# A change to a kernel

A Trainium2 kernel in Tile. Each change is traced through the code before it is run; then its result is given, and at the end why.

## The inputs

From the reference program:

~~~python
D_MODEL = 1024
BATCH = 1
SEQ = 512
DEPTH = 1
N_META = 16
D_FF = 2816
D_CONV = 512
CONV_WIDTH = 31
D_SSM = 512
SSM_GROUP = 16
N_SSM_GROUPS = D_SSM // SSM_GROUP
SSM_STATE = 64
N_BRANCHES = 2
D_IN = 2 * D_CONV + D_SSM + N_BRANCHES * D_MODEL
DT_MIN = 1e-3
DT_MAX = 1e-1
EPS = 1e-6
kernel_name = "hybrid_meta_conformer_conv_s5_gated_macaron"
~~~

The reference program's inputs, by name, type and shape:

~~~text
x: float32 [1, 512, 1024]
meta_tokens: float32 [16, 1024]
ffn1_norm: float32 [1, 1024]
ffn1_w1: float32 [1, 1024, 2816]
ffn1_w3: float32 [1, 1024, 2816]
ffn1_w2: float32 [1, 2816, 1024]
mix_norm: float32 [1, 1024]
w_in: float32 [1, 1024, 3584]
b_gate: float32 [1, 2048]
conv_dw: float32 [1, 31, 512]
conv_dw_b: float32 [1, 512]
conv_ln_g: float32 [1, 512]
conv_ln_b: float32 [1, 512]
conv_proj: float32 [1, 512, 1024]
ssm_lam_re: float32 [1, 32, 64]
ssm_lam_im: float32 [1, 32, 64]
ssm_log_dt: float32 [1, 32]
ssm_b_re: float32 [1, 32, 64, 16]
ssm_b_im: float32 [1, 32, 64, 16]
ssm_c_re: float32 [1, 32, 16, 64]
ssm_c_im: float32 [1, 32, 16, 64]
ssm_d: float32 [1, 512]
ssm_w_v: float32 [1, 512, 1024]
ssm_w_g: float32 [1, 512, 1024]
w_out: float32 [1, 1024, 1024]
ffn2_norm: float32 [1, 1024]
ffn2_w1: float32 [1, 1024, 2816]
ffn2_w3: float32 [1, 1024, 2816]
ffn2_w2: float32 [1, 2816, 1024]
final_norm: float32 [1024]
~~~

## The kernel

This version passes the check below.

~~~python
import math
from contextlib import ExitStack
import concourse.bass as bass
import concourse.tile as tile
from concourse import mybir
from concourse.masks import make_identity
from concourse._compat import with_exitstack
F32 = mybir.dt.float32
F32R = mybir.dt.float32r
I32 = mybir.dt.int32
AF = mybir.ActivationFunctionType
ALU = mybir.AluOpType
P = 128
NMETA = 16
S = 512
L = S + NMETA
D = 1024
KD = D // P
FF = 2816
CHUNKS = (8, 8, 6)
DC = 512
KC = DC // P
CW = 31
G = 32
H = 16
T = 8
C = L // T
CM = NMETA // T
CX = C - CM
HALF = L // 2
EPS = 1e-6
MAGIC = float(1.5 * 2 ** 23)
@with_exitstack
def tile_hybrid_block(
    ctx: ExitStack, tc: tile.TileContext,
    x, meta_tokens, ffn1_norm, ffn1_w1, ffn1_w3, ffn1_w2, mix_norm, w_in, b_gate,
    conv_dw, conv_dw_b, conv_ln_g, conv_ln_b, conv_proj,
    lam_re, lam_im, log_dt, b_re, b_im, c_re, c_im, d_skip, w_v, w_g, w_out,
    ffn2_norm, ffn2_w1, ffn2_w3, ffn2_w2, final_norm, out,
):
    nc = tc.nc
    x, out = x[0], out[0]
    (ffn1_norm, ffn1_w1, ffn1_w3, ffn1_w2, mix_norm, w_in, b_gate, conv_dw, conv_dw_b,
     conv_ln_g, conv_ln_b, conv_proj, lam_re, lam_im, log_dt, b_re, b_im, c_re, c_im, d_skip,
     w_v, w_g, w_out, ffn2_norm, ffn2_w1, ffn2_w3, ffn2_w2) = (
        a[0] for a in (ffn1_norm, ffn1_w1, ffn1_w3, ffn1_w2, mix_norm, w_in, b_gate, conv_dw,
                       conv_dw_b, conv_ln_g, conv_ln_b, conv_proj, lam_re, lam_im, log_dt,
                       b_re, b_im, c_re, c_im, d_skip, w_v, w_g, w_out, ffn2_norm, ffn2_w1,
                       ffn2_w3, ffn2_w2))
    V, A, PL = nc.vector, nc.scalar, nc.gpsimd
    cst = ctx.enter_context(tc.tile_pool(name="cst", bufs=1))
    hp = ctx.enter_context(tc.tile_pool(name="hp", bufs=1))
    op = ctx.enter_context(tc.tile_pool(name="op", bufs=1))
    rawp = ctx.enter_context(tc.tile_pool(name="rawp", bufs=4))
    wsp = ctx.enter_context(tc.tile_pool(name="wsp", bufs=3))
    tp = ctx.enter_context(tc.tile_pool(name="tp", bufs=2))
    rp = ctx.enter_context(tc.tile_pool(name="rp", bufs=2))
    psp = ctx.enter_context(tc.tile_pool(name="psp", bufs=3, space=bass.MemoryType.PSUM))
    psm = ctx.enter_context(tc.tile_pool(name="psm", bufs=2, space=bass.MemoryType.PSUM))
    seq = [0]
    def nm(s):
        seq[0] += 1
        return f"{s}_{seq[0]}"
    def pair():
        return psp.tile([P, 2, 512], F32, tag="pp", name=nm("pp"))
    def bank():
        return psm.tile([P, 512], F32, tag="pm", name=nm("pm"))
    def tmp():
        return tp.tile([P, L], F32, tag="t", name=nm("t"), bufs=4)
    def tmp2(tag="m", bufs=2):
        return tp.tile([P, L], F32, tag=tag, name=nm(tag), bufs=bufs)
    ident = cst.tile([P, P], F32, name="ident")
    make_identity(nc, ident)
    ones = cst.tile([P, P], F32, name="ones")
    V.memset(ones, 1.0)
    mhalf = cst.tile([P, 1], F32, name="mhalf")
    V.memset(mhalf, -0.5)
    def cols(ap, n, name):
        t = cst.tile([P, n], F32, name=name)
        A.dma_start(t, ap.rearrange("(k p) -> p k", p=P))
        return t
    h = [hp.tile([P, T, C], F32, name=f"h{k}") for k in range(KD)]
    hv = [t.rearrange("p t c -> p (t c)") for t in h]
    xh = [op.tile([P, L], F32R, tag=f"xh{k}", name=f"xh{k}") for k in range(KD)]
    xl = [op.tile([P, L], F32R, tag=f"xl{k}", name=f"xl{k}") for k in range(KD)]
    def half2(ap):
        return ap.rearrange("p (n c) -> p n c", n=2)
    def split(hi, lo, src):
        A.copy(hi, src)
        V.tensor_tensor(lo, src, hi.bitcast(F32), op=ALU.subtract)
    def load_w(ap, nk, ncol=P):
        raw = rawp.tile([P, 8 * P], F32, tag="raw", name=nm("raw"))
        n = nk * ncol
        nc.sync.dma_start(raw[:, :n].rearrange("p (k c) -> p k c", k=nk),
                          ap.rearrange("(k p) c -> p k c", p=P))
        hi = wsp.tile([P, 8 * P], F32R, tag="whi", name=nm("whi"))
        lo = wsp.tile([P, 8 * P], F32R, tag="wlo", name=nm("wlo"))
        split(hi[:, :n], lo[:, :n], raw[:, :n])
        return (hi[:, :n].rearrange("p (k c) -> p k c", k=nk),
                lo[:, :n].rearrange("p (k c) -> p k c", k=nk))
    def mm3(outs, w, mov, nk, off=0):
        wh, wl = w
        for k in range(nk):
            for j, (a, lo) in enumerate(((wh, 0), (wl, 0), (wh, 1))):
                for n, o in enumerate(outs):
                    nc.tensor.matmul(o, a[:, k, off:off + P], mov(k, n, lo),
                                     start=(k == 0 and j == 0), stop=(k == nk - 1 and j == 2))
    def operand(k, src, gcol, n):
        dh, dl = xh[k][:, :n], xl[k][:, :n]
        if len(src.shape) == 3:
            dh = dh.rearrange("p (t c) -> p t c", t=T)
            dl = dl.rearrange("p (t c) -> p t c", t=T)
        A.activation(dh, src, AF.Copy, scale=gcol)
        V.scalar_tensor_tensor(dl, src, gcol, dh.bitcast(F32), op0=ALU.mult, op1=ALU.subtract)
    class SumSq:
        def __init__(self, n):
            self.n, self.acc = n, None
        def add(self, src):
            n = self.n
            sq = tmp2("sqa", 1) if self.acc is None else tmp2("sq")
            o = sq[:, :n]
            if len(src.shape) == 3:
                o = o.rearrange("p (t c) -> p t c", t=T)
            A.activation(o, src, AF.Square)
            if self.acc is None:
                self.acc = sq
            else:
                PL.tensor_tensor(self.acc[:, :n], self.acc[:, :n], sq[:, :n], op=ALU.add)
        def rstd(self, n_mean):
            n = self.n
            nb = -(-n // P)
            ps = bank()
            rc = cst.tile([P, 2, 8], F32, tag="rc", name=nm("rc"), bufs=2)
            if n % P:
                V.memset(rc[:, 0, nb - 1:nb], 1.0)
            for b in range(nb):
                w = min(P, n - b * P)
                nc.tensor.matmul(ps[:w, b:b + 1], self.acc[:, b * P:b * P + w], ones[:, 0:1],
                                 start=True, stop=True)
                if b == n // P - 1:
                    V.tensor_scalar(rc[:, 0, :b + 1], ps[:, :b + 1], 1.0 / n_mean, EPS,
                                    op0=ALU.mult, op1=ALU.add)
                elif w < P:
                    V.tensor_scalar(rc[:w, 0, b:b + 1], ps[:w, b:b + 1], 1.0 / n_mean, EPS,
                                    op0=ALU.mult, op1=ALU.add)
            PL.tensor_tensor(rc[:, 1, :nb], rc[:, 0, :nb], mhalf.to_broadcast([P, nb]), op=ALU.pow)
            r = rp.tile([P, L], F32, tag="r", name=nm("r"))
            for b in range(nb):
                w = min(P, n - b * P)
                if b % 4 == 0:
                    ps = bank()
                nc.tensor.matmul(ps[:, (b % 4) * P:(b % 4) * P + w],
                                 rc[:w, 1, b:b + 1].to_broadcast([w, P]), ident[:w, :w],
                                 start=True, stop=True)
                if b % 4 == 3 or b == nb - 1:
                    lo = b // 4 * 512
                    m = b * P + w - lo
                    V.tensor_copy(r[:, lo:lo + m], ps[:, :m])
            return r
    def mov528(k, n, lo):
        return (xl if lo else xh)[k][:, n * HALF:(n + 1) * HALF]
    def mov512(k, n, lo):
        return (xl if lo else xh)[k][:, :S]
    def movx(k, n, lo):
        return (xl if lo else xh)[k].rearrange("p (t c) -> p t c", t=T)[:, :, CM:]
    def ffn_up(hid, w1, w3, f, r, full, hh, hl):
        cs = slice(f * P, (f + 1) * P)
        wa = load_w(w1[:, cs], KD)
        if full:
            pa = pair()
            oa = pa[:, :, :HALF]
            mm3([pa[:, 0, :HALF], pa[:, 1, :HALF]], wa, mov528, KD)
        else:
            pa = pair()
            oa = pa[:, 0, :]
            mm3([oa], wa, mov512, KD)
        wb = load_w(w3[:, cs], KD)
        if full:
            pb = pair()
            ob = pb[:, :, :HALF]
            mm3([pb[:, 0, :HALF], pb[:, 1, :HALF]], wb, mov528, KD)
        else:
            ob = pa[:, 1, :]
            mm3([ob], wb, mov512, KD)
        n = L if full else S
        vw = half2 if full else (lambda a: a)
        t1, t2 = tmp()[:, :n], tmp()[:, :n]
        rr = vw(r[:, :n])
        V.tensor_tensor(vw(t1), oa, rr, op=ALU.mult)
        A.activation(t1, t1, AF.Silu)
        V.tensor_tensor(vw(t2), ob, rr, op=ALU.mult)
        V.tensor_tensor(t2, t2, t1, op=ALU.mult)
        a = hid.tile([P, L], F32R, tag="hh", name=nm("hh"))
        b = hid.tile([P, L], F32R, tag="hl", name=nm("hl"))
        split(a[:, :n], b[:, :n], t2)
        hh.append(a)
        hl.append(b)
    GH = G * H
    kd = tc.dram_tile([H, G * (2 * T - 1) * H], F32, name="kd")
    kdv = kd.rearrange("h (g l k) -> h g l k", g=G, l=2 * T - 1)
    bd = tc.dram_tile([P, G * P], F32, name="bd")
    cd = tc.dram_tile([P, T * GH], F32, name="cd")
    ud = tc.dram_tile([DC, L], F32, name="ud")
    yd = tc.dram_tile([DC, S], F32, name="yd")
    ucol = cst.tile([P, 2, G], F32, name="ucol")
    r8 = cst.tile([P, G], F32, name="r8")
    def prepare_ssm(prep):
        sm = {}
        def small(name):
            if name not in sm:
                sm[name] = prep.tile([P, G], F32, tag="s_" + name, name="s_" + name)
            return sm[name]
        def big(tag, name):
            return prep.tile([P, GH], F32, tag=tag, name=name)
        def g3d(t):
            return t.rearrange("p (g h) -> p g h", g=G)
        sgn = small("sgn")
        V.memset(sgn[:64, 0:1], 1.0)
        V.memset(sgn[64:, 0:1], -1.0)
        sg = sgn[:, 0:1]
        nat = prep.tile([G, 3, P], F32, name="nat")
        for j in range(2):
            cs = slice(j * 64, (j + 1) * 64)
            A.dma_start(nat[:, 0, cs], lam_re)
            A.dma_start(nat[:, 1, cs], lam_im)
        ldt = prep.tile([G, 1], F32, name="ldt")
        A.dma_start(ldt, log_dt.rearrange("(g o) -> g o", o=1))
        V.memset(nat[:, 2, :], 0.0)
        V.tensor_scalar(nat[:, 2, :], nat[:, 2, :], ldt, None, op0=ALU.add)
        ps = bank()
        for j in range(3):
            nc.tensor.transpose(ps[:, j * G:(j + 1) * G], nat[:, j, :], ident[:G, :G])
        lr, li, ld = small("lr"), small("li"), small("ld")
        for j, t in enumerate((lr, li, ld)):
            V.tensor_copy(t, ps[:, j * G:(j + 1) * G])
        def ts(o, i, a, op0, b=None, op1=None):
            if op1 is None:
                V.tensor_scalar(o, i, a, None, op0=op0)
            else:
                V.tensor_scalar(o, i, a, b, op0=op0, op1=op1)
        def tt(o, a, b, op):
            V.tensor_tensor(o, a, b, op=op)
        def stt(o, a, s, b, op0, op1):
            V.scalar_tensor_tensor(o, a, s, b, op0=op0, op1=op1)
        mul, add, sub = ALU.mult, ALU.add, ALU.subtract
        nn, rr, pw = small("nn"), small("rr"), small("pw")
        ii = prep.tile([P, G], I32, name="ii")
        def exp_parts(y, em):
            ts(y, y, -87.0, ALU.max, 88.0, ALU.min)
            ts(nn, y, 1.4426950408889634, mul, MAGIC, add)
            ts(nn, nn, MAGIC, sub)
            stt(rr, nn, -0.693359375, y, mul, add)
            stt(rr, nn, 2.12194440e-4, rr, mul, add)
            cf = [1.0 / math.factorial(k) for k in range(8, 0, -1)]
            ts(em, rr, cf[0], mul)
            for c in cf[1:]:
                stt(em, em, c, rr, add, mul)
            ts(ii, nn, 127.0, add, float(2 ** 23), mul)
            V.tensor_copy(pw, ii.bitcast(F32))
        dt, ex, em, th = small("dt"), small("ex"), small("em"), small("th")
        e1 = small("e1")
        exp_parts(ld, e1)
        stt(dt, e1, 1.0, pw, add, mul)
        xx = small("xx")
        tt(xx, lr, dt, mul)
        tt(th, li, dt, mul)
        exp_parts(xx, e1)
        stt(ex, e1, 1.0, pw, add, mul)
        tt(em, e1, pw, mul)
        stt(em, pw, -1.0, em, add, add)
        ts(nn, th, 1.0 / (2 * math.pi), mul, MAGIC, add)
        ts(nn, nn, MAGIC, sub)
        stt(th, nn, -6.28125, th, mul, add)
        stt(th, nn, -1.9350051879882812e-3, th, mul, add)
        stt(th, nn, -3.0199159819567e-7, th, mul, add)
        ts(th, th, 0.5, mul)
        ts(th, th, -1.6, ALU.max, 1.6, ALU.min)
        v2, sn, cn = small("v2"), small("sn"), small("cn")
        tt(v2, th, th, mul)
        sf = [(-1) ** k / math.factorial(2 * k + 1) for k in range(7, 0, -1)]
        ts(sn, v2, sf[0], mul)
        for c in sf[1:]:
            stt(sn, sn, c, v2, add, mul)
        stt(sn, sn, 1.0, th, add, mul)
        cf = [(-1) ** k / math.factorial(2 * k) for k in range(8, 0, -1)]
        ts(cn, v2, cf[0], mul)
        for c in cf[1:]:
            stt(cn, cn, c, v2, add, mul)
        ts(cn, cn, 1.0, add)
        cm, sy, cy = small("cm"), small("sy"), small("cy")
        tt(cm, sn, sn, mul)
        ts(cm, cm, -2.0, mul)
        stt(sy, sn, 2.0, cn, mul, mul)
        ts(cy, cm, 1.0, add)
        pr = [None] + [small(f"ar{l}") for l in range(1, T + 1)]
        pi = [None] + [small(f"ai{l}") for l in range(1, T + 1)]
        tt(pr[1], ex, cy, mul)
        tt(pi[1], ex, sy, mul)
        nr, den, fr, fi, q = small("nr"), small("den"), small("fr"), small("fi"), small("q")
        tt(nr, em, cy, mul)
        tt(nr, nr, cm, add)
        tt(den, lr, lr, mul)
        tt(q, li, li, mul)
        tt(den, den, q, add)
        V.reciprocal(den, den)
        tt(fr, nr, lr, mul)
        tt(q, pi[1], li, mul)
        tt(fr, fr, q, add)
        tt(fr, fr, den, mul)
        tt(fi, pi[1], lr, mul)
        tt(q, nr, li, mul)
        tt(fi, fi, q, sub)
        tt(fi, fi, den, mul)
        def cmul(o_r, o_i, a_r, a_i, b_r, b_i):
            tt(o_r, a_r, b_r, mul)
            tt(q, a_i, b_i, mul)
            tt(o_i, a_r, b_i, mul)
            tt(den, a_i, b_r, mul)
            tt(o_r, o_r, q, sub)
            tt(o_i, o_i, den, add)
        for l in range(2, T + 1):
            cmul(pr[l], pi[l], pr[l // 2], pi[l // 2], pr[l - l // 2], pi[l - l // 2])
        tt(r8, ex, ex, mul)
        tt(r8, r8, r8, mul)
        tt(r8, r8, r8, mul)
        ts(sy, sy, sg, mul)
        tr, ti = small("nr"), small("fr2")
        cmul(tr, ti, cy, sy, cy, sy)
        cmul(cy, sy, tr, ti, tr, ti)
        cmul(ucol[:, 0, :], ucol[:, 1, :], cy, sy, cy, sy)
        def bc(t):
            return t.unsqueeze(2).to_broadcast([P, G, H])
        pb1, pb2 = big("b1", "pb1"), big("b2", "pb2")
        bre, bim = b_re.rearrange("g p h -> p g h"), b_im.rearrange("g p h -> p g h")
        A.dma_start(g3d(pb1)[:64], bre)
        A.dma_start(g3d(pb1)[64:], bim)
        A.dma_start(g3d(pb2)[:64], bim)
        A.dma_start(g3d(pb2)[64:], bre)
        ts(pb2[:64], pb2[:64], -1.0, mul)
        t1, t2 = big("b3", "bt1"), big("b4", "bt2")
        p1, p2 = big("b5", "p1"), big("b6", "p2")
        def lin(o, s1, m1, s2, m2, op, t):
            o = o if len(o.shape) == 3 else g3d(o)
            PL.tensor_tensor(g3d(t), bc(s2), g3d(m2), op=mul)
            PL.tensor_tensor(o, bc(s1), g3d(m1), op=mul)
            PL.tensor_tensor(o, o, g3d(t), op=op)
        lin(p1, fr, pb1, fi, pb2, add, t1)
        lin(p2, fr, pb2, fi, pb1, sub, t2)
        xm = prep.tile([P, G, T, H], F32, tag="q16", name="xm")
        xg = xm.rearrange("p g l h -> p g (l h)")
        V.tensor_copy(xm[:, :, 0, :], g3d(p1))
        for l in range(1, T):
            lin(xm[:, :, l, :], pr[l], p1, pi[l], p2, add, (t1, t2)[l % 2])
        cn1, cn2 = big("b1", "cn1"), big("b2", "cn2")
        n1, n2 = (t.rearrange("p (j q) -> p j q", j=4) for t in (cn1, cn2))
        cre, cim = (a.rearrange("(j g) h p -> (g h) j p", j=4) for a in (c_re, c_im))
        A.dma_start(n1[:, :, :64], cre)
        A.dma_start(n1[:, :, 64:], cim)
        A.dma_start(n2[:, :, :64], cim)
        A.dma_start(n2[:, :, 64:], cre)
        pc1, pc2 = bank(), bank()
        for j in range(4):
            nc.tensor.transpose(pc1[:, j * P:(j + 1) * P], n1[:, j, :], ident)
            nc.tensor.transpose(pc2[:, j * P:(j + 1) * P], n2[:, j, :], ident)
        q1, q2 = big("b7", "q1"), big("b8", "q2")
        V.tensor_scalar(q1, pc1, sg, None, op0=mul)
        V.tensor_scalar(q2, pc2, -1.0, None, op0=mul)
        d0, dk = small("d0"), big("b1", "dk")
        V.memset(d0, 0.0)
        A.dma_start(d0[:H, :], d_skip.rearrange("(g h) -> h g", h=H))
        PL.tensor_tensor(g3d(dk), bc(d0), ident[:, :H].unsqueeze(1).to_broadcast([P, G, H]), op=mul)
        ps = bank()
        for g in range(G):
            nc.tensor.matmul(ps[:, g * H:(g + 1) * H], xg[:, g, :], g3d(q1)[:, g, :],
                             start=True, stop=True)
        kall = big("b3", "kall")
        V.tensor_tensor(kall, ps, dk, op=add)
        zero = big("b2", "zero")
        PL.memset(zero, 0.0)
        for l in range(T - 1):
            A.dma_start(kdv[:, :, l, :], g3d(zero)[:H])
        for l in range(T):
            A.dma_start(kdv[:, :, T - 1 + l, :], g3d(kall)[l * H:(l + 1) * H])
        for q8 in range(8):
            ps = bank()
            for g in range(4):
                nc.tensor.matmul(ps[:, g * P:(g + 1) * P], xg[:, q8 * 4 + g, :], ident,
                                 start=True, stop=True)
            stg = big(("b5", "b6")[q8 % 2], nm("bst"))
            A.copy(stg, ps)
            A.dma_start(bd[:, q8 * 4 * P:(q8 + 1) * 4 * P], stg)
        cm_ = prep.tile([P, G, T, H], F32, tag="q16", name="cmat")
        for l in range(T):
            lin(cm_[:, :, l, :], pr[l + 1], q1, pi[l + 1], q2, add, (t1, t2)[l % 2])
        A.dma_start(cd, cm_.rearrange("p g l h -> p (g l h)"))
    with ExitStack() as st:
        prep = st.enter_context(tc.tile_pool(name="prep", bufs=1))
        hid = st.enter_context(tc.tile_pool(name="hid1", bufs=9))
        xta = prep.tile([P, 4, D], F32, tag="q16", name="xta")
        xt = [xta[:, k, :] for k in range(4)]
        xv = x.rearrange("(c t) d -> t c d", t=T)
        mt = prep.tile([NMETA, D], F32, name="mt")
        for k in range(4):
            for j in range(2):
                (nc.sync if j == 0 else A).dma_start(xt[k][j * 64:(j + 1) * 64, :], xv[2 * k + j])
        A.dma_start(mt, meta_tokens)
        g1 = cols(ffn1_norm, KD, "g1")
        ss = SumSq(L)
        for k in range(KD):
            ps = pair()
            ds = slice(k * P, (k + 1) * P)
            for q in range(4):
                nc.tensor.transpose(ps[:, 0, q * P:(q + 1) * P], xt[q][:, ds], ident)
            nc.tensor.transpose(ps[:, 1, :NMETA], mt[:, ds], ident[:NMETA, :NMETA])
            V.tensor_copy(h[k][:, :, CM:], ps[:, 0, :].rearrange("p (t c) -> p t c", t=T))
            V.tensor_copy(h[k][:, :, :CM].rearrange("p t c -> p c t"),
                          ps[:, 1, :NMETA].rearrange("p (c t) -> p c t", t=T))
            operand(k, hv[k], g1[:, k:k + 1], L)
            ss.add(hv[k])
        r = ss.rstd(D)
        g2 = cols(mix_norm, KD, "g2")
        g3 = cols(ffn2_norm, KD, "g3")
        bg = cols(b_gate, 2 * KD, "bg")
        dwb = cols(conv_dw_b, KC, "dwb")
        lng = cols(conv_ln_g, KC, "lng")
        lnb = cols(conv_ln_b, KC, "lnb")
        dwn = prep.tile([CW, DC], F32, name="dwn")
        A.dma_start(dwn, conv_dw)
        dwt = cst.tile([P, KC, CW], F32, name="dwt")
        ps = bank()
        for i in range(KC):
            nc.tensor.transpose(ps[:, i * CW:(i + 1) * CW], dwn[:, i * P:(i + 1) * P],
                                ident[:CW, :CW])
        V.tensor_copy(dwt.rearrange("p k w -> p (k w)"), ps[:, :KC * CW])
        f0 = 0
        ssn = SumSq(L)
        for ci, nf in enumerate(CHUNKS):
            hh, hl = [], []
            for f in range(f0, f0 + nf):
                ffn_up(hid, ffn1_w1, ffn1_w3, f, r, True, hh, hl)
            if ci == 0:
                prepare_ssm(prep)
            last = ci == len(CHUNKS) - 1
            for k in range(KD):
                w = load_w(ffn1_w2[f0 * P:(f0 + nf) * P, k * P:(k + 1) * P], nf)
                ps = pair()
                mm3([ps[:, 0, :HALF], ps[:, 1, :HALF]], w,
                    lambda q, n, lo: (hl if lo else hh)[q][:, n * HALF:(n + 1) * HALF], nf)
                V.scalar_tensor_tensor(half2(hv[k]), ps[:, :, :HALF], 0.5, half2(hv[k]),
                                       op0=ALU.mult, op1=ALU.add)
                if last:
                    operand(k, hv[k], g2[:, k:k + 1], L)
                    ssn.add(hv[k])
            f0 += nf
        r = ssn.rstd(D)
    with ExitStack() as st:
        mx = st.enter_context(tc.tile_pool(name="mx", bufs=1))
        sp = st.enter_context(tc.tile_pool(name="sp", bufs=2))
        rh = half2(r)
        rx = r.rearrange("p (t c) -> p t c", t=T)[:, :, CM:]
        def win(col):
            return load_w(w_in[:, col * P:(col + 1) * P], KD)
        def t8(ap):
            return ap.rearrange("p (t c) -> p t c", t=T)
        def proj(col):
            w = win(col)
            ps = pair()
            mm3([ps[:, 0, :HALF], ps[:, 1, :HALF]], w, mov528, KD)
            return ps[:, :, :HALF]
        sa, sz, ub = {}, {}, {}
        et = []
        def ssm_tables(i):
            e = mx.tile([P, 2, 8, C], F32, tag=f"e{i}", name=f"e{i}")
            cur = sp.tile([P, 2, 8], F32, tag="cur", name=nm("cur"))
            ec, es = e[:, 0], e[:, 1]
            PL.tensor_copy(cur, ucol[:, :, i * 8:(i + 1) * 8])
            PL.memset(ec[:, :, 0:1], 1.0)
            PL.memset(es[:, :, 0:1], 0.0)
            m = 1
            while m < C:
                n = min(m, C - m)
                w = sp.tile([P, 8 * 32], F32, tag="tw", name=nm("tw"), bufs=1)
                w2 = w[:, :8 * n].rearrange("p (g c) -> p g c", g=8)
                def cb(j):
                    return cur[:, j, :].unsqueeze(2).to_broadcast([P, 8, n])
                PL.tensor_tensor(ec[:, :, m:m + n], ec[:, :, :n], cb(0), op=ALU.mult)
                PL.tensor_tensor(w2, es[:, :, :n], cb(1), op=ALU.mult)
                PL.tensor_tensor(ec[:, :, m:m + n], ec[:, :, m:m + n], w2, op=ALU.subtract)
                PL.tensor_tensor(es[:, :, m:m + n], es[:, :, :n], cb(0), op=ALU.mult)
                PL.tensor_tensor(w2, ec[:, :, :n], cb(1), op=ALU.mult)
                PL.tensor_tensor(es[:, :, m:m + n], es[:, :, m:m + n], w2, op=ALU.add)
                m *= 2
                if m < C:
                    w3 = sp.tile([P, 16], F32, tag="tw3", name=nm("tw3"), bufs=1).rearrange("p (a g) -> p a g", a=2)
                    PL.tensor_tensor(w3[:, 0], cur[:, 1], cur[:, 1], op=ALU.mult)
                    PL.tensor_tensor(w3[:, 1], cur[:, 0], cur[:, 1], op=ALU.mult)
                    PL.tensor_tensor(cur[:, 0], cur[:, 0], cur[:, 0], op=ALU.mult)
                    PL.tensor_tensor(cur[:, 0], cur[:, 0], w3[:, 0], op=ALU.subtract)
                    PL.tensor_scalar(cur[:, 1], w3[:, 1], 2.0, None, op0=ALU.mult)
            et.append(e)
        def ssm_in(i):
            ps = proj(8 + i)
            u = tmp2()
            V.tensor_tensor(half2(u), ps, rh, op=ALU.mult)
            A.dma_start(ud[i * P:(i + 1) * P, :], u)
            ut = sp.tile([P, 8, C], F32, tag="u", name=nm("u"))
            for lag in range(T):
                t = T - 1 - lag
                A.dma_start(ut[lag * H:(lag + 1) * H],
                            ud[i * P:(i + 1) * P, t * C:(t + 1) * C]
                            .rearrange("(g h) c -> h g c", h=H))
            ub[i] = ut
        def swap(dst, src):
            A.dma_start(dst[:64], src[64:])
            A.dma_start(dst[64:], src[:64])
        def f2(t):
            return t.rearrange("p g c -> p (g c)")
        def ssm_state(i):
            raw = rawp.tile([P, 8 * P], F32, tag="raw", name=nm("bm"))
            nc.sync.dma_start(raw, bd[:, i * 8 * P:(i + 1) * 8 * P])
            pb = [bank(), bank()]
            for g in range(8):
                nc.tensor.matmul(pb[g // 4][:, (g % 4) * C:(g % 4 + 1) * C],
                                 raw[:, g * P:(g + 1) * P], ub[i][:, g, :], start=True, stop=True)
            a = sp.tile([P, 8, C], F32, tag="a", name=nm("a"))
            b = sp.tile([P, 8, C], F32, tag="b", name=nm("b"))
            ec, es = et[i][:, 0], et[i][:, 1]
            for j in range(2):
                A.copy(f2(a)[:, j * HALF:(j + 1) * HALF], pb[j][:, :HALF])
            swap(b, a)
            PL.tensor_tensor(a, a, ec, op=ALU.mult)
            V.tensor_tensor(b, b, es, op=ALU.mult)
            V.tensor_tensor(a, a, b, op=ALU.add)
            z = sp.tile([P, 8, C], F32, tag="a", name=nm("z"))
            for g in range(8):
                gi = i * 8 + g
                V.tensor_tensor_scan(z[:, g, :], r8[:, gi:gi + 1].to_broadcast([P, C]), a[:, g, :],
                                     0.0, op0=ALU.mult, op1=ALU.add)
            b = sp.tile([P, 8, C], F32, tag="b", name=nm("zb"))
            swap(b, z)
            s = sp.tile([P, 8, C + 1], F32, tag="s", name=nm("s"))
            PL.memset(s[:, :, 0:1], 0.0)
            PL.tensor_tensor(z, z, ec, op=ALU.mult)
            V.tensor_tensor(b, b, es, op=ALU.mult)
            V.tensor_tensor(s[:, :, 1:], z, b, op=ALU.subtract)
            sa[i] = s
        def ssm_out(i):
            tr = rawp.tile([P, 8 * P], F32, tag="raw", name=nm("tm"))
            cr = rawp.tile([P, 8 * P], F32, tag="raw", name=nm("cm"))
            for lag in range(T):
                nc.sync.dma_start(tr[lag * H:(lag + 1) * H].rearrange("p (g k) -> p g k", g=8),
                                  kdv[:, i * 8:(i + 1) * 8, lag:lag + T, :]
                                  .rearrange("h g l k -> h g (l k)"))
            nc.sync.dma_start(cr, cd[:, i * 8 * P:(i + 1) * 8 * P])
            pb = [bank(), bank()]
            for g in range(8):
                o = pb[g // 4][:, (g % 4) * CX:(g % 4 + 1) * CX]
                nc.tensor.matmul(o, tr[:, g * P:(g + 1) * P], ub[i][:, g, CM:], start=True, stop=False)
                nc.tensor.matmul(o, cr[:, g * P:(g + 1) * P], sa[i][:, g, CM:C], start=False, stop=True)
            y = tmp2()[:, :S]
            for j in range(2):
                A.activation(y[:, j * 4 * CX:(j + 1) * 4 * CX], pb[j][:, :4 * CX],
                             AF.Gelu_apprx_tanh)
            y3 = y.rearrange("p (g c) -> p g c", g=8)
            for t in range(T):
                A.dma_start(yd[i * P:(i + 1) * P, t * CX:(t + 1) * CX]
                            .rearrange("(g h) c -> h g c", h=H), y3[t * H:(t + 1) * H])
            yf = tmp2()[:, :S]
            nc.sync.dma_start(yf, yd[i * P:(i + 1) * P, :])
            yy = mx.tile([P, 2, 8 * C], F32R, tag=f"e{i}", name=f"yy{i}")
            yh, yl = yy[:, 0, :S], yy[:, 1, :S]
            split(yh, yl, yf)
            return yh, yl
        zt, acc = {}, {}
        def conv_in(i):
            pv, pg = proj(i), proj(KC + i)
            z = mx.tile([P, 2 * T - 1, C + 2], F32, tag=f"z{i}", name=f"z{i}")
            PL.memset(z[:, :, 0:2], 0.0)
            PL.memset(z[:, :T - 1, 2:3], 0.0)
            a, b = tmp(), tmp()
            V.tensor_tensor(half2(a), pg, rh, op=ALU.mult)
            A.activation(a, a, AF.Sigmoid)
            V.tensor_tensor(half2(b), pv, rh, op=ALU.mult)
            V.tensor_tensor(z[:, T - 1:, 2:], t8(a), t8(b), op=ALU.mult)
            PL.tensor_copy(z[:, :T - 1, 3:], z[:, T:, 2:C + 1])
            zt[i] = z
            acc[i] = mx.tile([P, S], F32, tag=f"acc{i}", name=f"acc{i}")
        def tap(i, j):
            q, m = divmod(j, T)
            src = zt[i][:, T - 1 - m:2 * T - 1 - m, 4 - q:4 - q + CX]
            w = dwt[:, i, CW - 1 - j:CW - j]
            o = t8(acc[i])
            if j == 0:
                A.activation(o, src, AF.Identity, bias=dwb[:, i:i + 1], scale=w)
            elif i == KC - 1:
                p = sp.tile([P, S], F32, tag="tp3", name=nm("tp3"), bufs=1)
                A.activation(t8(p), src, AF.Copy, scale=w)
                PL.tensor_tensor(acc[i], acc[i], p, op=ALU.add)
            else:
                V.scalar_tensor_tensor(o, src, w, o, op0=ALU.mult, op1=ALU.add)
        taps = [(i, j) for i in range(KC - 1) for j in range(CW)]
        taps3 = [(KC - 1, j) for j in range(CW)]
        def some_taps(n):
            for _ in range(min(n, len(taps))):
                tap(*taps.pop(0))
            for _ in range(min((n + 2) // 3, len(taps3))):
                tap(*taps3.pop(0))
        gate = {}
        def gates(u):
            ps = pair()
            for j in range(2):
                w = win(12 + u + j)
                mm3([ps[:, j, :]], w, movx, KD)
                gt = mx.tile([P, S], F32, tag=f"g{u + j}", name=f"g{u + j}")
                V.tensor_tensor(t8(gt), t8(ps[:, j, :]), rx, op=ALU.mult)
                A.activation(gt, gt, AF.Sigmoid, bias=bg[:, u + j:u + j + 1])
                gate[u + j] = gt
        yhl = {}
        for i in range(4):
            ssm_tables(i)
        for i in range(2):
            ssm_in(i)
        conv_in(0)
        ssm_state(0)
        ssm_in(2)
        conv_in(1)
        ssm_state(1)
        yhl[0] = ssm_out(0)
        ssm_in(3)
        conv_in(2)
        ssm_state(2)
        yhl[1] = ssm_out(1)
        conv_in(3)
        ssm_state(3)
        yhl[2] = ssm_out(2)
        gates(0)
        some_taps(8)
        yhl[3] = ssm_out(3)
        for u in range(2, 16, 2):
            gates(u)
            some_taps(8)
        def w512(w, d):
            return load_w(w[:, d * P:(d + 2) * P], KC, 2 * P)
        for d in range(0, KD, 2):
            wv_, wg_ = w512(w_v, d), w512(w_g, d)
            for j in range(2):
                ps = pair()
                my = lambda k, n, lo: yhl[k][lo]
                mm3([ps[:, 0, :]], wg_, my, KC, j * P)
                mm3([ps[:, 1, :]], wv_, my, KC, j * P)
                a = tmp()[:, :S]
                A.activation(a, ps[:, 0, :], AF.Sigmoid)
                V.tensor_tensor(a, ps[:, 1, :], a, op=ALU.mult)
                gt = gate[KD + d + j]
                PL.tensor_tensor(gt, gt, a, op=ALU.mult)
                some_taps(6)
        some_taps(len(taps) * 3 + 100)
        sm_ = tmp2()[:, :S]
        V.tensor_tensor(sm_, acc[0], acc[1], op=ALU.add)
        V.tensor_tensor(sm_, sm_, acc[2], op=ALU.add)
        V.tensor_tensor(sm_, sm_, acc[3], op=ALU.add)
        ps = bank()
        nc.tensor.matmul(ps, ones, sm_, start=True, stop=True)
        mean = tmp2()[:, :S]
        A.mul(mean, ps, 1.0 / DC)
        sq = SumSq(S)
        for i in range(KC):
            V.tensor_tensor(acc[i], acc[i], mean, op=ALU.subtract)
            sq.add(acc[i])
        rc = sq.rstd(DC)[:, :S]
        chl = {}
        for i in range(KC):
            V.tensor_tensor(acc[i], acc[i], rc, op=ALU.mult)
            A.activation(acc[i], acc[i], AF.Silu, bias=lnb[:, i:i + 1], scale=lng[:, i:i + 1])
            zz = mx.tile([P, 2, S], F32R, tag=f"z{i}", name=f"zz{i}")
            split(zz[:, 0, :], zz[:, 1, :], acc[i])
            chl[i] = zz
        mh = {}
        for d in range(0, KD, 2):
            wc_ = w512(conv_proj, d)
            ps = pair()
            for j in range(2):
                mm3([ps[:, j, :]], wc_, lambda k, n, lo: chl[k][:, lo, :], KC, j * P)
                a = tmp()[:, :S]
                V.tensor_tensor(a, ps[:, j, :], gate[d + j], op=ALU.mult)
                PL.tensor_tensor(a, a, gate[KD + d + j], op=ALU.add)
                m0 = mx.tile([P, S], F32R, tag=f"g{d + j}", name=f"mh{d + j}")
                m1 = mx.tile([P, S], F32R, tag=f"g{KD + d + j}", name=f"ml{d + j}")
                split(m0, m1, a)
                mh[d + j] = (m0, m1)
        ssn = SumSq(S)
        for d in range(KD):
            w = load_w(w_out[:, d * P:(d + 1) * P], KD)
            ps = pair()
            mm3([ps[:, 0, :]], w, lambda k, n, lo: mh[k][lo], KD)
            V.tensor_tensor(h[d][:, :, CM:], h[d][:, :, CM:], t8(ps[:, 0, :]), op=ALU.add)
            operand(d, h[d][:, :, CM:], g3[:, d:d + 1], S)
            ssn.add(h[d][:, :, CM:])
        r = ssn.rstd(D)
    with ExitStack() as st:
        fin = st.enter_context(tc.tile_pool(name="fin", bufs=1))
        hid = st.enter_context(tc.tile_pool(name="hid2", bufs=8))
        id2 = fin.tile([P, P], F32, name="id2")
        V.tensor_scalar(id2, ident, 2.0, None, op0=ALU.mult)
        gfb = fin.tile([P, D], F32, name="gfb")
        A.dma_start(gfb, final_norm.rearrange("(o d) -> o d", o=1).broadcast_to([P, D]))
        f0 = 0
        hd = {}
        for ci, nf in enumerate(CHUNKS):
            hh, hl = [], []
            for f in range(f0, f0 + nf):
                ffn_up(hid, ffn2_w1, ffn2_w3, f, r, False, hh, hl)
            if ci == len(CHUNKS) - 1:
                break
            for k in range(0, KD, 2):
                ps = pair()
                for j in range(2):
                    w = load_w(ffn2_w2[f0 * P:(f0 + nf) * P, (k + j) * P:(k + j + 1) * P], nf)
                    mm3([ps[:, j, :]], w, lambda q, n, lo: (hl if lo else hh)[q][:, :S], nf)
                    if ci == 0:
                        hx = fin.tile([P, S], F32, name=f"hx{k + j}")
                        hd[k + j] = hx
                        V.scalar_tensor_tensor(t8(hx), t8(ps[:, j, :]), 0.5, h[k + j][:, :, CM:],
                                               op0=ALU.mult, op1=ALU.add)
                    else:
                        hx = hd[k + j]
                        V.scalar_tensor_tensor(hx, ps[:, j, :], 0.5, hx, op0=ALU.mult, op1=ALU.add)
            f0 += nf
        wts = []
        for q in range(nf):
            raw = rawp.tile([P, 8 * P], F32, tag="raw", name=nm("raw"))
            nc.sync.dma_start(raw, ffn2_w2[(f0 + q) * P:(f0 + q + 1) * P, :])
            if q < 3:
                a = fin.tile([P, D], F32R, name=f"fh{q}")
                b = fin.tile([P, D], F32R, name=f"fl{q}")
            else:
                a = wsp.tile([P, 8 * P], F32R, tag="whi", name=nm("whi"))
                b = wsp.tile([P, 8 * P], F32R, tag="wlo", name=nm("wlo"))
            split(a, b, raw)
            wts.append((a, b))
        ov = out.rearrange("(c t) d -> t c d", t=T)
        for m in range(4):
            ps = pair()
            for j in range(2):
                for q in range(4):
                    k = 4 * j + q
                    nc.tensor.matmul(ps[:, j, q * P:(q + 1) * P], hd[k][:, m * P:(m + 1) * P], id2,
                                     start=(q == 0), stop=False)
            for q in range(nf):
                tk = slice(m * P, (m + 1) * P)
                for jj, (a, b) in enumerate(((hh[q], 0), (hh[q], 1), (hl[q], 0))):
                    for j in range(2):
                        nc.tensor.matmul(ps[:, j, :], a[:, tk], wts[q][b][:, j * 512:(j + 1) * 512],
                                         start=False, stop=(q == nf - 1 and jj == 2))
            ssq = fin.tile([P, 2], F32, tag="ssq", name=nm("ssq"), bufs=2)
            rs = fin.tile([P, 2], F32, tag="rs", name=nm("rs"), bufs=2)
            jk = tmp()[:, :S]
            for j in range(2):
                A.activation(jk, ps[:, j, :], AF.Square, accum_out=ssq[:, j:j + 1])
            V.tensor_tensor(rs[:, 0:1], ssq[:, 0:1], ssq[:, 1:2], op=ALU.add)
            V.tensor_scalar(rs[:, 0:1], rs[:, 0:1], 1.0 / D, 4 * EPS, op0=ALU.mult, op1=ALU.add)
            PL.tensor_tensor(rs[:, 1:2], rs[:, 0:1], mhalf, op=ALU.pow)
            o = rawp.tile([P, 8 * P], F32, tag="raw", name=nm("o"))
            for j in range(2):
                V.scalar_tensor_tensor(o[:, j * 512:(j + 1) * 512], ps[:, j, :], rs[:, 1:2],
                                       gfb[:, j * 512:(j + 1) * 512], op0=ALU.mult, op1=ALU.mult)
            for j in range(2):
                (nc.sync if j == 0 else A).dma_start(ov[2 * m + j], o[j * 64:(j + 1) * 64, :])
_INS = ["x", "meta_tokens", "ffn1_norm", "ffn1_w1", "ffn1_w3", "ffn1_w2", "mix_norm", "w_in",
        "b_gate", "conv_dw", "conv_dw_b", "conv_ln_g", "conv_ln_b", "conv_proj", "ssm_lam_re",
        "ssm_lam_im", "ssm_log_dt", "ssm_b_re", "ssm_b_im", "ssm_c_re", "ssm_c_im", "ssm_d",
        "ssm_w_v", "ssm_w_g", "w_out", "ffn2_norm", "ffn2_w1", "ffn2_w3", "ffn2_w2", "final_norm"]
def kernel(**inputs):
    import numpy as _np
    import concourse.bacc as _bacc
    import concourse.tile as _tile
    from concourse import mybir as _mybir
    from concourse.bass_utils import run_bass_kernel_spmd as _run
    nc = _bacc.Bacc("TRN2", target_bir_lowering=False, num_devices=1)
    arrays, args = {}, []
    for name in _INS:
        a = _np.ascontiguousarray(inputs[name])
        arrays[f"in_{name}_dram"] = a
        args.append(nc.dram_tensor(f"in_{name}_dram", a.shape, _mybir.dt.from_np(a.dtype), kind="ExternalInput").ap())
    args.append(nc.dram_tensor("out_0_dram", (1, S, D), _mybir.dt.float32, kind="ExternalOutput").ap())
    with _tile.TileContext(nc, schedule_with_timeline_sim=True) as tc:
        tile_hybrid_block(tc, *args)
    r = _run(nc, [arrays], core_ids=[0])
    return r.results[0]["out_0_dram"]
~~~

## The check

Each version is built for the chip and then run in the instruction-level simulator with its race detector on. The run must end, and the outputs must be finite and agree with the reference within bounds. A version can fail by a data race, a semaphore race, a deadlock, NaN or inf, wrong values, a read of memory that it has not written, or a refusal by the build. The simulator fills memory that was never written with NaN and refuses most reads of bytes that still belong to an earlier tile. Tile gives a tile its slot at its first write; tiles of one tag take their slots in the order in which the code first writes them, while other ready work may be reordered; a deadlock over slots is found when the kernel is built.

## Change 1, to the kernel above

~~~diff
--- before.py
+++ after.py
@@ -52,9 +52,9 @@
     hp = ctx.enter_context(tc.tile_pool(name="hp", bufs=1))
     op = ctx.enter_context(tc.tile_pool(name="op", bufs=1))
     rawp = ctx.enter_context(tc.tile_pool(name="rawp", bufs=4))
-    wsp = ctx.enter_context(tc.tile_pool(name="wsp", bufs=3))
+    wsp = ctx.enter_context(tc.tile_pool(name="wsp", bufs=4))
     tp = ctx.enter_context(tc.tile_pool(name="tp", bufs=2))
-    rp = ctx.enter_context(tc.tile_pool(name="rp", bufs=2))
+    rp = ctx.enter_context(tc.tile_pool(name="rp", bufs=1))
     psp = ctx.enter_context(tc.tile_pool(name="psp", bufs=3, space=bass.MemoryType.PSUM))
     psm = ctx.enter_context(tc.tile_pool(name="psm", bufs=2, space=bass.MemoryType.PSUM))
     seq = [0]
@@ -163,9 +163,9 @@
         return (xl if lo else xh)[k][:, :S]
     def movx(k, n, lo):
         return (xl if lo else xh)[k].rearrange("p (t c) -> p t c", t=T)[:, :, CM:]
-    def ffn_up(hid, w1, w3, f, r, full, hh, hl):
+    def ffn_up(hid, w1, w3, f, r, full, hh, hl, pre=None):
         cs = slice(f * P, (f + 1) * P)
-        wa = load_w(w1[:, cs], KD)
+        wa = pre[0] if pre else load_w(w1[:, cs], KD)
         if full:
             pa = pair()
             oa = pa[:, :, :HALF]
@@ -174,7 +174,7 @@
             pa = pair()
             oa = pa[:, 0, :]
             mm3([oa], wa, mov512, KD)
-        wb = load_w(w3[:, cs], KD)
+        wb = pre[1] if pre else load_w(w3[:, cs], KD)
         if full:
             pb = pair()
             ob = pb[:, :, :HALF]
@@ -369,26 +369,29 @@
         V.memset(d0, 0.0)
         A.dma_start(d0[:H, :], d_skip.rearrange("(g h) -> h g", h=H))
         PL.tensor_tensor(g3d(dk), bc(d0), ident[:, :H].unsqueeze(1).to_broadcast([P, G, H]), op=mul)
-        ps = bank()
-        for g in range(G):
-            nc.tensor.matmul(ps[:, g * H:(g + 1) * H], xg[:, g, :], g3d(q1)[:, g, :],
-                             start=True, stop=True)
-        kall = big("b3", "kall")
-        V.tensor_tensor(kall, ps, dk, op=add)
+        iq = []
+        for j in range(2):
+            t = prep.tile([P, 3, P + H], F32, name=f"iq{j}")
+            PL.tensor_copy(t[:, :, :P], ident.unsqueeze(1).to_broadcast([P, 3, P]))
+            iq.append(t)
+        for g0 in range(0, G, 3):
+            n = min(3, G - g0)
+            ps = bank()[:, :3 * (P + H)].rearrange("p (g q) -> p g q", g=3)
+            t = iq[g0 // 3 % 2]
+            PL.tensor_copy(t[:, :n, P:], g3d(q1)[:, g0:g0 + n, :])
+            for g in range(n):
+                nc.tensor.matmul(ps[:, g, :], xg[:, g0 + g, :], t[:, g, :], start=True, stop=True)
+            V.tensor_tensor(g3d(dk)[:, g0:g0 + n, :], ps[:, :n, P:], g3d(dk)[:, g0:g0 + n, :],
+                            op=add)
+            stg = big(("b5", "b6")[g0 // 3 % 2], nm("bst"))[:, :n * P]
+            A.copy(stg.rearrange("p (g q) -> p g q", g=n), ps[:, :n, :P])
+            A.dma_start(bd[:, g0 * P:(g0 + n) * P], stg)
         zero = big("b2", "zero")
         PL.memset(zero, 0.0)
         for l in range(T - 1):
             A.dma_start(kdv[:, :, l, :], g3d(zero)[:H])
         for l in range(T):
-            A.dma_start(kdv[:, :, T - 1 + l, :], g3d(kall)[l * H:(l + 1) * H])
-        for q8 in range(8):
-            ps = bank()
-            for g in range(4):
-                nc.tensor.matmul(ps[:, g * P:(g + 1) * P], xg[:, q8 * 4 + g, :], ident,
-                                 start=True, stop=True)
-            stg = big(("b5", "b6")[q8 % 2], nm("bst"))
-            A.copy(stg, ps)
-            A.dma_start(bd[:, q8 * 4 * P:(q8 + 1) * 4 * P], stg)
+            A.dma_start(kdv[:, :, T - 1 + l, :], g3d(dk)[l * H:(l + 1) * H])
         cm_ = prep.tile([P, G, T, H], F32, tag="q16", name="cmat")
         for l in range(T):
             lin(cm_[:, :, l, :], pr[l + 1], q1, pi[l + 1], q2, add, (t1, t2)[l % 2])
@@ -396,28 +399,31 @@
     with ExitStack() as st:
         prep = st.enter_context(tc.tile_pool(name="prep", bufs=1))
         hid = st.enter_context(tc.tile_pool(name="hid1", bufs=9))
+        g1 = cols(ffn1_norm, KD, "g1")
+        mt = prep.tile([NMETA, D], F32, name="mt")
+        A.dma_start(mt, meta_tokens)
+        warm = cst.tile([P, 1], F32, name="warm")
+        A.activation(warm, mhalf, AF.Silu)
         xta = prep.tile([P, 4, D], F32, tag="q16", name="xta")
-        xt = [xta[:, k, :] for k in range(4)]
         xv = x.rearrange("(c t) d -> t c d", t=T)
-        mt = prep.tile([NMETA, D], F32, name="mt")
-        for k in range(4):
-            for j in range(2):
-                (nc.sync if j == 0 else A).dma_start(xt[k][j * 64:(j + 1) * 64, :], xv[2 * k + j])
-        A.dma_start(mt, meta_tokens)
-        g1 = cols(ffn1_norm, KD, "g1")
+        first = None
+        for hf in range(2):
+            cs = slice(hf * 512, (hf + 1) * 512)
+            for k in range(4):
+                for j in range(2):
+                    (nc.sync if j == 0 else A).dma_start(xta[j * 64:(j + 1) * 64, k, cs],
+                                                         xv[2 * k + j][:, cs])
         ss = SumSq(L)
         for k in range(KD):
             ps = pair()
             ds = slice(k * P, (k + 1) * P)
             for q in range(4):
-                nc.tensor.transpose(ps[:, 0, q * P:(q + 1) * P], xt[q][:, ds], ident)
+                nc.tensor.transpose(ps[:, 0, q * P:(q + 1) * P], xta[:, q, ds], ident)
             nc.tensor.transpose(ps[:, 1, :NMETA], mt[:, ds], ident[:NMETA, :NMETA])
             V.tensor_copy(h[k][:, :, CM:], ps[:, 0, :].rearrange("p (t c) -> p t c", t=T))
             V.tensor_copy(h[k][:, :, :CM].rearrange("p t c -> p c t"),
                           ps[:, 1, :NMETA].rearrange("p (c t) -> p c t", t=T))
             operand(k, hv[k], g1[:, k:k + 1], L)
-            ss.add(hv[k])
-        r = ss.rstd(D)
         g2 = cols(mix_norm, KD, "g2")
         g3 = cols(ffn2_norm, KD, "g3")
         bg = cols(b_gate, 2 * KD, "bg")
@@ -432,12 +438,16 @@
             nc.tensor.transpose(ps[:, i * CW:(i + 1) * CW], dwn[:, i * P:(i + 1) * P],
                                 ident[:CW, :CW])
         V.tensor_copy(dwt.rearrange("p k w -> p (k w)"), ps[:, :KC * CW])
+        up = [load_w(w[:, :P], KD) for w in (ffn1_w1, ffn1_w3)]
+        for k in range(KD):
+            ss.add(hv[k])
+        r = ss.rstd(D)
         f0 = 0
         ssn = SumSq(L)
         for ci, nf in enumerate(CHUNKS):
             hh, hl = [], []
             for f in range(f0, f0 + nf):
-                ffn_up(hid, ffn1_w1, ffn1_w3, f, r, True, hh, hl)
+                ffn_up(hid, ffn1_w1, ffn1_w3, f, r, True, hh, hl, up if f == 0 else None)
             if ci == 0:
                 prepare_ssm(prep)
             last = ci == len(CHUNKS) - 1
@@ -605,21 +615,27 @@
                 tap(*taps.pop(0))
             for _ in range(min((n + 2) // 3, len(taps3))):
                 tap(*taps3.pop(0))
-        gate = {}
-        def gates(u):
+        def gates(us, tags):
             ps = pair()
-            for j in range(2):
-                w = win(12 + u + j)
+            res = []
+            for j, u in enumerate(us):
+                w = win(12 + u)
                 mm3([ps[:, j, :]], w, movx, KD)
-                gt = mx.tile([P, S], F32, tag=f"g{u + j}", name=f"g{u + j}")
+                gt = mx.tile([P, S], F32, tag=tags[j], name=nm("gate"))
                 V.tensor_tensor(t8(gt), t8(ps[:, j, :]), rx, op=ALU.mult)
-                A.activation(gt, gt, AF.Sigmoid, bias=bg[:, u + j:u + j + 1])
-                gate[u + j] = gt
+                A.activation(gt, gt, AF.Sigmoid, bias=bg[:, u:u + 1])
+                res.append(gt)
+            return res
+        def w512(w, d):
+            return load_w(w[:, d * P:(d + 2) * P], KC, 2 * P)
         yhl = {}
+        gs = []
+        def gates_s(d):
+            gs.extend(gates((KD + d, KD + d + 1), (f"gs{d}", f"gs{d + 1}")))
         for i in range(4):
             ssm_tables(i)
-        for i in range(2):
-            ssm_in(i)
+        ssm_in(0)
+        ssm_in(1)
         conv_in(0)
         ssm_state(0)
         ssm_in(2)
@@ -633,14 +649,12 @@
         conv_in(3)
         ssm_state(3)
         yhl[2] = ssm_out(2)
-        gates(0)
-        some_taps(8)
+        gates_s(0)
+        some_taps(9)
         yhl[3] = ssm_out(3)
-        for u in range(2, 16, 2):
-            gates(u)
-            some_taps(8)
-        def w512(w, d):
-            return load_w(w[:, d * P:(d + 2) * P], KC, 2 * P)
+        for d in range(2, KD, 2):
+            gates_s(d)
+            some_taps(9)
         for d in range(0, KD, 2):
             wv_, wg_ = w512(w_v, d), w512(w_g, d)
             for j in range(2):
@@ -651,9 +665,9 @@
                 a = tmp()[:, :S]
                 A.activation(a, ps[:, 0, :], AF.Sigmoid)
                 V.tensor_tensor(a, ps[:, 1, :], a, op=ALU.mult)
-                gt = gate[KD + d + j]
-                PL.tensor_tensor(gt, gt, a, op=ALU.mult)
+                PL.tensor_tensor(gs[d + j], gs[d + j], a, op=ALU.mult)
                 some_taps(6)
+        gc = gates((0, 1), ("gc0", "gc1"))
         some_taps(len(taps) * 3 + 100)
         sm_ = tmp2()[:, :S]
         V.tensor_tensor(sm_, acc[0], acc[1], op=ALU.add)
@@ -676,16 +690,19 @@
             split(zz[:, 0, :], zz[:, 1, :], acc[i])
             chl[i] = zz
         mh = {}
+        ml = [mx.tile([P, 2, 8 * C], F32R, tag=f"e{i}", name=f"ml{i}") for i in range(4)]
         for d in range(0, KD, 2):
+            if d:
+                gc = gates((d, d + 1), ("gc0", "gc1"))
             wc_ = w512(conv_proj, d)
             ps = pair()
             for j in range(2):
                 mm3([ps[:, j, :]], wc_, lambda k, n, lo: chl[k][:, lo, :], KC, j * P)
                 a = tmp()[:, :S]
-                V.tensor_tensor(a, ps[:, j, :], gate[d + j], op=ALU.mult)
-                PL.tensor_tensor(a, a, gate[KD + d + j], op=ALU.add)
-                m0 = mx.tile([P, S], F32R, tag=f"g{d + j}", name=f"mh{d + j}")
-                m1 = mx.tile([P, S], F32R, tag=f"g{KD + d + j}", name=f"ml{d + j}")
+                V.tensor_tensor(a, ps[:, j, :], gc[j], op=ALU.mult)
+                PL.tensor_tensor(a, a, gs[d + j], op=ALU.add)
+                m0 = mx.tile([P, S], F32R, tag=f"gs{d + j}", name=f"mh{d + j}")
+                m1 = ml[d // 2][:, j, :S]
                 split(m0, m1, a)
                 mh[d + j] = (m0, m1)
         ssn = SumSq(S)
@@ -746,26 +763,28 @@
                     k = 4 * j + q
                     nc.tensor.matmul(ps[:, j, q * P:(q + 1) * P], hd[k][:, m * P:(m + 1) * P], id2,
                                      start=(q == 0), stop=False)
-            for q in range(nf):
-                tk = slice(m * P, (m + 1) * P)
-                for jj, (a, b) in enumerate(((hh[q], 0), (hh[q], 1), (hl[q], 0))):
-                    for j in range(2):
+            tk = slice(m * P, (m + 1) * P)
+            for j in range(2):
+                for q in range(nf):
+                    for jj, (a, b) in enumerate(((hh[q], 0), (hh[q], 1), (hl[q], 0))):
                         nc.tensor.matmul(ps[:, j, :], a[:, tk], wts[q][b][:, j * 512:(j + 1) * 512],
                                          start=False, stop=(q == nf - 1 and jj == 2))
             ssq = fin.tile([P, 2], F32, tag="ssq", name=nm("ssq"), bufs=2)
             rs = fin.tile([P, 2], F32, tag="rs", name=nm("rs"), bufs=2)
-            jk = tmp()[:, :S]
+            o = rawp.tile([P, 8 * P], F32, tag="raw", name=nm("o"))
+            oh = [o[:, j * 512:(j + 1) * 512] for j in range(2)]
             for j in range(2):
-                A.activation(jk, ps[:, j, :], AF.Square, accum_out=ssq[:, j:j + 1])
+                A.activation(tmp()[:, :S], ps[:, j, :], AF.Square, accum_out=ssq[:, j:j + 1])
+                V.tensor_tensor(oh[j], ps[:, j, :], gfb[:, j * 512:(j + 1) * 512], op=ALU.mult)
             V.tensor_tensor(rs[:, 0:1], ssq[:, 0:1], ssq[:, 1:2], op=ALU.add)
             V.tensor_scalar(rs[:, 0:1], rs[:, 0:1], 1.0 / D, 4 * EPS, op0=ALU.mult, op1=ALU.add)
             PL.tensor_tensor(rs[:, 1:2], rs[:, 0:1], mhalf, op=ALU.pow)
-            o = rawp.tile([P, 8 * P], F32, tag="raw", name=nm("o"))
+            V.tensor_scalar(oh[0], oh[0], rs[:, 1:2], None, op0=ALU.mult)
+            A.activation(oh[1], oh[1], AF.Copy, scale=rs[:, 1:2])
             for j in range(2):
-                V.scalar_tensor_tensor(o[:, j * 512:(j + 1) * 512], ps[:, j, :], rs[:, 1:2],
-                                       gfb[:, j * 512:(j + 1) * 512], op0=ALU.mult, op1=ALU.mult)
-            for j in range(2):
-                (nc.sync if j == 0 else A).dma_start(ov[2 * m + j], o[j * 64:(j + 1) * 64, :])
+                for t in range(2):
+                    (nc.sync if t == 0 else A).dma_start(
+                        ov[2 * m + t][:, j * 512:(j + 1) * 512], oh[j][t * 64:(t + 1) * 64, :])
 _INS = ["x", "meta_tokens", "ffn1_norm", "ffn1_w1", "ffn1_w3", "ffn1_w2", "mix_norm", "w_in",
         "b_gate", "conv_dw", "conv_dw_b", "conv_ln_g", "conv_ln_b", "conv_proj", "ssm_lam_re",
         "ssm_lam_im", "ssm_log_dt", "ssm_b_re", "ssm_b_im", "ssm_c_re", "ssm_c_im", "ssm_d",
~~~

### Trace

1. Hunks in order.
 - Pools: `wsp` goes from 3 to 4 slots per tag; `rp` (tag "r") goes from 2 to 1.
 - `ffn_up`: new argument `pre`, which supplies the two weight pairs.
 - `prepare_ssm`: the separate kernel-tap and `bd` loops become one loop over groups of 3, with tiles `iq0`, `iq1`, one `bank()` per trip, `dk` updated in place, staging tags b5/b6.
 - Opening: `x` loaded in half columns, new `warm` tile, `ss.add` moved after the transposes, `up` preloaded from `wsp`.
 - Mixer: `gates(us, tags)` with tags gs0..gs7 and gc0, gc1; the conv gates are now made late, in the `conv_proj` loop; `ml` halves live in tags e0..e3.
 - Tail: matmul loops reordered, `gfb` multiplied first, four output DMAs per m.

2. SBUF, first block, since `wsp` grows. Bytes per partition, small tiles rounded to 32:
 - cst: 512+512+32 (mhalf)+256 (ucol)+128 (r8)+128 (rc)+96 (g1-g3)+64 (bg)+96 (dwb, lng, lnb)+512 (dwt)+32 (warm) = 2368.
 - h 8×2112 = 16896; xh/xl 16×2112 = 33792; raw 4×4096 = 16384; wsp 2×4×4096 = 32768; tp 9×2112 = 19008; rp 2112.
 - prep: q16 16384, b1-b8 16384, 42 small ×128 = 5376, nat 1536, ldt 32, ii 128, mt 4096, dwn 2048, iq 2×1728 = 3456; sum 49440.
 - hid1: 18×2112 = 38016.
 The total is 210784. The Trainium skill's SBUF page gives about 208 KiB usable, 212992. It fits with about 2,000 to spare.
 Common pools are 123328. Mixer: e 16896 + z 16320 + acc 8192 + gs/gc 20480, plus about 20 KiB for `sp`; about 205 KB. Last block: fin about 45.7 KB and hid2 33792; about 203 KB. Both fit.

3. `prepare_ssm`. Trips g0 = 0, 3, ..., 30; n is 3 until the last, where g0 = 30 gives n = 2. A trip uses 3×144 = 432 fp32 columns, inside one 512-column bank. Each matmul has `start=True, stop=True` on its own 144 columns, so a later flag clear does not lose data. Does the tap part come out right? Column range `P:` holds `q1` for that group, so `ps[:, :n, P:]` equals the old product, and `ps[:, :n, :P]` the old identity product. `dk` is read and written at the same elements. `iq` identity columns are written once, before the loop; `t[:, :n, P:]` is written before each use, and a rewrite two trips later is a tracked write after read. GpSimd touches only SBUF here. `bd` columns g0*128..(g0+n)*128 reach 4096 at the last trip. Tags b5/b6 last held `p1`, `p2`, whose readers are the `xm` lines above; they free. This hunk closes.

4. Opening and preload. `xta[j*64:(j+1)*64, k, cs]` covers both halves for k = 0..3 and j = 0, 1, so every byte a transpose reads is written. `warm` reads `mhalf`, memset earlier. `up` takes two of four slots in each of `whi`, `wlo`; `ffn_up` with f = 0 reads both, and f = 1 onward loads anew. `up[0]` is written before any later tile of those tags. `ss` ends before `ssn.add` first writes tag sqa. Nothing is left open.

5. `rp` with one slot. Its writers are the `V.tensor_copy(r[:, lo:lo+m], ps[:, :m])` lines of each `rstd` call, five in all if the calls are counted as ss, ssn of FFN1, `sq` of the conv norm, and ssn of the mixer; that is four, not five.
 - Tile R1 (ss): read by FFN1 `ffn_up`; all those reads come before R2, and R2 depends on FFN1 output, not the reverse. R1 frees.
 - Tile R2 (`r = ssn.rstd(D)`): viewed as `rh` and `rx = r.rearrange(...)[:, :, CM:]`.
 - Tile R3 (`rc = sq.rstd(DC)[:, :S]`).
 - Tile R4 (mixer ssn).
 Question: are all reads of R2 able to finish before R3's first write?

6. Readers of R2: `ssm_in`, `conv_in` and `gates`, through `V.tensor_tensor(t8(gt), t8(ps[:, j, :]), rx, op=ALU.mult)`. Calls to `gates` are four `gates_s(d)`, then `gc = gates((0, 1), ...)` before `sm_`, and then, inside the `conv_proj` loop, `if d: gc = gates((d, d + 1), ("gc0", "gc1"))` for d = 2, 4, 6. Those three stand after `rc = sq.rstd(DC)`. They still read R2, since `rx` is bound once and `rstd`'s `r` is local. R3 therefore cannot have the single slot until the gates of d = 2, 4, 6 have read R2.

7. Could those gates simply be scheduled ahead of R3? Test the chain for d = 2. The product with `rx` is the first write of a new tile in tag gc0, and `mx` has `bufs=1`. The slot is held by the gate of d = 0, whose last reader is `V.tensor_tensor(a, ps[:, j, :], gc[j], op=ALU.mult)`. That `ps` comes from `mm3([ps[:, j, :]], wc_, lambda k, n, lo: chl[k][:, lo, :], KC, j * P)`. `chl[k]` is split from `acc[i]` after `V.tensor_tensor(acc[i], acc[i], rc, op=ALU.mult)`, which reads R3.
 So R3's first write waits for R2's release; that waits for the d = 2 product; that waits for slot gc0; that waits for the d = 0 multiply; that waits for `chl`; and `chl` waits for R3. The cycle is closed, with no alternative slot at either tag. Reordering cannot break it. With two `rp` slots R3 would have taken the one R1 left, so the reduced count is what closes it.

8. Remaining mixer places. `ml` tiles in e0..e3 replace `yy`, whose readers are the `w_v`/`w_g` matmuls, earlier; `ml[d // 2][:, j, :S]` covers each of the eight halves. `mh` in tag gs{d+j} waits for the `gs` read just before it. These close by themselves.

9. Tail. Per j the identity matmuls open the bank with `start=(q == 0)`, and the next groups accumulate with `start=False`; `stop` is the last of that j. ScalarE's Square and VectorE's `gfb` product read the same bank; per the Trainium skill's PSUM page that must be ordered, and Tile serializes same-bank accesses by two engines. `oh` halves are scaled by `rs[:, 1:2]`, then stored; the four DMAs cover rows t and column halves j. The arithmetic is unchanged apart from rounding.

10. Weighing. The space sums fit, and the values in the SSM, gate and tail hunks agree with the old ones. One fault remains, and it holds on every schedule: tag "r" with one slot, while R2 is still read after R3 is wanted, and tag gc0 tying those reads back to R3. The forecast is a deadlock over slots, found while the kernel is built.

Verdict before the run: it deadlocks (chance of passing: 3 in 100).

### Result

The version deadlocked.

~~~text
DeadlockException: Deadlock detected!
Tile whi_746_7130 (needed by I-7132, InstTensorCopy from kernel.py::89) is waiting for a slot of tag 'whi' of pool 'wsp' (bufs=4); all of that tag's slots are held by whi_724_6976, whi_731_7020, whi_735_7053, whi_739_7086.
Tile raw_764_7271 (needed by I-7272, InstDMACopy from kernel.py::94) is waiting for a slot of tag 'raw' of pool 'rawp' (bufs=4); all of that tag's slots are held by raw_745_7128, raw_749_7161, raw_753_7194, raw_760_7238.
Tile r_721_6943 (needed by I-6949, InstTensorCopy from kernel.py::158) is waiting for a slot of tag 'r' of pool 'rp' (bufs=1); all of that tag's slots are held by r_418_4651.
If the tiles on a line above must be live at the same time, raise bufs= for their tag or give some of them another tag.
  line 805, in kernel: with _tile.TileContext(nc, schedule_with_timeline_sim=True) as tc:
~~~

## Trying a fix

Steps 5 to 7 found this fault: `r_721_6943` is R3, the only slot of `rp` is held by R2, `r_418_4651`. The 'whi' and 'raw' lines are likely loads queued behind it. R3 needs a slot outside `rp`; the mixer has more room than the first block.

~~~diff
--- before.py
+++ after.py
@@ -127,5 +127,5 @@
             else:
                 PL.tensor_tensor(self.acc[:, :n], self.acc[:, :n], sq[:, :n], op=ALU.add)
-        def rstd(self, n_mean):
+        def rstd(self, n_mean, pool=rp):
             n = self.n
             nb = -(-n // P)
@@ -145,5 +145,5 @@
                                     op0=ALU.mult, op1=ALU.add)
             PL.tensor_tensor(rc[:, 1, :nb], rc[:, 0, :nb], mhalf.to_broadcast([P, nb]), op=ALU.pow)
-            r = rp.tile([P, L], F32, tag="r", name=nm("r"))
+            r = pool.tile([P, L], F32, tag="r", name=nm("r"))
             for b in range(nb):
                 w = min(P, n - b * P)
@@ -682,5 +682,5 @@
             V.tensor_tensor(acc[i], acc[i], mean, op=ALU.subtract)
             sq.add(acc[i])
-        rc = sq.rstd(DC)[:, :S]
+        rc = sq.rstd(DC, mx)[:, :S]
         chl = {}
         for i in range(KC):
~~~

R3 gets its own slot in `mx`, so it no longer waits for R2; the late gates can read R2, and R4 follows them in `rp`. The mixer grows by 2112 to 207616 bytes per partition, below the first block's unchanged 210784. The remaining tags are released by earlier lines. A hidden fault in the late gates, `ml` or the tail is the main risk, and looks small. Chance of passing: 92 in 100.

The patched version passed the check.

The run confirms that the wait on tag "r" was the fault, and that the late gates, `ml`, `iq` and the tail pass together; none was tested alone, and nothing was run on a chip. The patch cures the fault: `rc` gets its own slot in `mx`, with no added order. `rp` stays at `bufs=1`, so that part of the change survives; the price is 2112 bytes per partition in the mixer. No other place needs mending. That the 'whi' and 'raw' lines are queued loads was marked likely.

## Why change 1 failed

The rule, from the check's text, is that a tile gets its slot at its first write and that tiles of one tag are first written in code order. So a reader of the held tile must not need, even through other tags, the tile that waits for that slot. Before the change every `gates` call came before `rc`, and `rp` had two slots, of which `rc` could take the one that the first `rstd` result had left.

On a chip. The build stops while the instructions are being ordered, so no program exists and nothing reaches a chip.

The trace in hindsight. Step 7, resting on step 6, decided it.
Step 1 places all the late conv gates in the `conv_proj` loop; the pair for d = 0 is made before it, ahead of `sm_`, as step 6 has it.
Step 2 has a false number: "z 16320". A z tile is 15×68×4 = 4080 bytes, padded to 4096, so four take 16384; the mixer total becomes 205504 and still fits. Its first-block sum of 210784 recounts correctly.
Step 7 left out a second link: the d = 2 gates also stand behind the d = 0 `conv_proj` tile in tag "pp", whose `mm3` reads `chl`. The message lists neither gc0 nor "pp".
The trace named no second fault. The patched version passed with the `iq` loop, `up`, `ml` and the tail unchanged, which bears out the steps that closed them.

To carry over. When a change cuts a tag's slots or moves reads of one of its tiles later, list each reader's place against the first write of the tile that must take that slot, and check whether such a reader waits on that later tile, through its data or through the slots and the first-write order of other tags.
